# A change to a kernel

A Trainium2 kernel in Tile for eight cores. Each change is traced through the code before it is run; then its result is given, and at the end why.

## The inputs

From the reference program:

~~~python
D_MODEL = 1024
BATCH = 1
SEQ = 256
DEPTH = 2
N_A_LAYERS = DEPTH // 2
N_B_LAYERS = DEPTH - N_A_LAYERS
EPS = 1e-6
D_RNN = D_MODEL
RG_HEADS = 4
RG_BLOCK = D_RNN // RG_HEADS
CONV_W = 4
RG_C = 8.0
HEAD_DIM = 128
N_HEADS = D_MODEL // HEAD_DIM
D_ATT = N_HEADS * HEAD_DIM
MOBA_BLOCK = 256
MOBA_TOPK = 3
Q_CHUNK = 16
NEG_INF = -1e30
kernel_name = 'hawk_moba_yoco_hybrid'
_drawn_inputs = setup_float32
def setup_float32(seed: int = 0) -> dict:
    key = jax.random.key(0)
    ks = jax.random.split(key, 24)
    f32 = jnp.float32
    def nrm(k, shape, scale):
        return scale * jax.random.normal(k, shape, f32)
    a0 = jax.random.uniform(ks[12], (N_A_LAYERS, D_RNN), f32, 0.9, 0.999)
    s0 = a0 ** (1.0 / RG_C)
    return {
        'x': nrm(ks[0], (BATCH, SEQ, D_MODEL), 1.0),
        'c': nrm(ks[1], (BATCH, D_MODEL), 1.0),
        'mod_w': nrm(ks[2], (DEPTH, D_MODEL, 3 * D_MODEL), 0.5 * D_MODEL ** -0.5),
        'mod_b': nrm(ks[3], (DEPTH, 3 * D_MODEL), 0.02),
        'norm_g': 1.0 + nrm(ks[4], (DEPTH, D_MODEL), 0.02),
        'rg_w_in': nrm(ks[5], (N_A_LAYERS, D_MODEL, 2 * D_RNN), D_MODEL ** -0.5),
        'rg_conv_w': nrm(ks[6], (N_A_LAYERS, CONV_W, D_RNN), CONV_W ** -0.5),
        'rg_conv_b': nrm(ks[7], (N_A_LAYERS, D_RNN), 0.01),
        'rg_w_a': nrm(ks[8], (N_A_LAYERS, RG_HEADS, RG_BLOCK, RG_BLOCK), RG_BLOCK ** -0.5),
        'rg_b_a': nrm(ks[9], (N_A_LAYERS, D_RNN), 0.01),
        'rg_w_x': nrm(ks[10], (N_A_LAYERS, RG_HEADS, RG_BLOCK, RG_BLOCK), RG_BLOCK ** -0.5),
        'rg_b_x': nrm(ks[11], (N_A_LAYERS, D_RNN), 0.01),
        'rg_lambda': jnp.log(s0) - jnp.log1p(-s0),
        'rg_w_out': nrm(ks[13], (N_A_LAYERS, D_RNN, D_MODEL), D_RNN ** -0.5),
        'kv_norm_g': 1.0 + nrm(ks[14], (D_MODEL,), 0.02),
        'kv_mod_w': nrm(ks[15], (D_MODEL, 2 * D_MODEL), 0.5 * D_MODEL ** -0.5),
        'kv_mod_b': nrm(ks[16], (2 * D_MODEL,), 0.02),
        'w_kv': nrm(ks[17], (D_MODEL, 2 * D_ATT), D_MODEL ** -0.5),
        'att_w_in': nrm(ks[18], (N_B_LAYERS, D_MODEL, 2 * D_ATT), D_MODEL ** -0.5),
        'att_w_out': nrm(ks[19], (N_B_LAYERS, D_ATT, D_MODEL), D_ATT ** -0.5),
        'final_norm_g': 1.0 + nrm(ks[20], (D_MODEL,), 0.02),
    }
def setup_float32(seed=0):
    import zlib
    import numpy as np
    out = dict(_drawn_inputs(seed))
    spreads = {}
    factors = {'norm_g': 8.0,
     'rg_conv_b': 7.406,
     'rg_b_a': 8.0,
     'rg_b_x': 8.0,
     'kv_norm_g': 8.0,
     'kv_mod_b': 8.0,
     'final_norm_g': 2.957}
    for name, (base, spread) in spreads.items():
        noise = np.random.default_rng([zlib.crc32(name.encode()), seed]).standard_normal(out[name].shape)
        drawn = base * np.exp(spread * noise) if base else spread * noise
        out[name] = jnp.asarray(drawn.astype(out[name].dtype))
    for name, factor in factors.items():
        out[name] = (out[name] * factor).astype(out[name].dtype)
    return out
def setup_inputs():
    return {k: jnp.asarray(v).astype(jnp.bfloat16) for k, v in setup_float32(0).items()}
~~~

## The kernel

This version passes the check below.

~~~python
import concourse.bass as bass
from concourse import mybir
AF = mybir.ActivationFunctionType
ALU = mybir.AluOpType
AX = mybir.AxisListType
BF = mybir.dt.bfloat16
F32 = mybir.dt.float32
F16 = mybir.dt.float16
ALL = ("core_a", "core_b", "hbm")
G8 = [list(range(8))]
EPS = 1e-6
YS = 1.0 / 16
SC = 128.0 ** -0.5
QS = 1.0 / 64
def input_shard_spec():
    return {
        "c": (None, ALL),
        "mod_w": (None, ALL, None),
        "kv_mod_w": (ALL, None),
        "rg_conv_w": (None, None, ("core_a", "core_b")),
        "rg_conv_b": (None, ("core_a", "core_b")),
        "rg_w_a": (None, ("core_a", "core_b"), None, "hbm"),
        "rg_w_x": (None, ("core_a", "core_b"), None, "hbm"),
        "rg_b_a": (None, ALL),
        "rg_b_x": (None, ALL),
        "rg_lambda": (None, ALL),
        "rg_w_out": (None, None, ALL),
    }
def kernel(tc, ins, outs):
    nc = tc.nc
    with tc.tile_pool(name="sb", bufs=1) as sb, tc.tile_pool(
        name="ps", bufs=1, space=bass.MemoryType.PSUM
    ) as ps, tc.manual_schedule():
        _body(tc, nc, sb, ps, ins, outs)
def _body(tc, nc, sb, ps, ins, outs):
    V, S, P, T, Q = nc.vector, nc.scalar, nc.gpsimd, nc.tensor, nc.sync
    def st(name, shape, dt=BF):
        return sb.tile(list(shape), dt, name=name)
    def pt(name, shape, bank, dt=F32):
        return ps.tile(list(shape), dt, name=name, tag=f"b{bank}")
    def after(ins_, dep):
        tc.add_manual_dep(
            ins_.ins, dep.ins.name,
            mybir.DependencyInfo(mybir.DependencyClass.Sync, mybir.DependencyReason.DATA),
            reason="pace the loads",
        )
        return ins_
    cT = st("cT", [128, 1])
    wm0 = st("wm0", [128, 2048])
    xs = st("xs", [128, 2, 1024])
    prm = st("prm", [48, 128])
    prg = st("prg", [16, 128])
    prc = st("prc", [16, 128])
    prk = st("prk", [32, 128])
    wu = st("wu", [128, 8, 256])
    wg = st("wg", [128, 8, 128])
    wa = st("wa", [128, 2, 128])
    wx = st("wx", [128, 2, 128])
    wmr = st("wmr", [128, 6144])
    wo = st("wo", [128, 8, 128])
    wk = st("wk", [128, 4, 8, 128])
    w2 = st("w2", [128, 8, 1024])
    fg = st("fg", [128, 256])
    m0a = st("m0a", [128, 8, 16], F32)
    mra = st("mra", [128, 8, 40], F32)
    mga = st("mga", [128, 8, 8], F32)
    ya = [st(f"ya{h}", [128, 8, 128], F16) for h in range(2)]
    xa = st("xa", [128, 8, 2, 128], F16)
    sa = st("sa", [8, 2, 128])
    xr = st("xr", [128, 8, 32], F16)
    oa = st("oa", [128, 8, 32], F16)
    fa = st("fa", [128, 8, 256])
    Q.dma_start(out=cT[:], in_=ins["c"].rearrange("a p -> p a"))
    Q.dma_start(out=wm0[:], in_=ins["mod_w"][0, :, 0:2048])
    xv = ins["x"][0].rearrange("(t p) d -> p t d", p=128)
    for t in range(2):
        Q.dma_start(out=xs[:, t, :], in_=xv[:, t, :])
    P.dma_start(out=prm[0:48, :], in_=ins["mod_b"].rearrange("l (m p) -> (l m) p", p=128))
    S.dma_start(out=prg[:], in_=ins["norm_g"].rearrange("l (m p) -> (l m) p", p=128))
    S.preload_act_table_set("natural_log_exp_and_others")
    wz = st("wz", [128, 512])
    V.memset(wz[:], 0.0)
    ones = st("ones", [128, 128])
    V.memset(ones[:], 1.0)
    epsc = st("epsc", [128, 1], F32)
    V.memset(epsc[:], EPS)
    us = st("us", [128, 2, 260], F16)
    V.memset(us[:, :, 0:3], 0.0)
    ident = st("ident", [128, 128])
    P.affine_select(
        out=ident[:], in_=ones[:], pattern=[[1, 128]], compare_op=ALU.is_equal,
        fill=0.0, base=0, channel_multiplier=-1,
    )
    rows = {}
    at = 0
    for name, ap in (
        ("conv_w", ins["rg_conv_w"][0].rearrange("j (h p) -> (j h) p", p=128)),
        ("conv_b", ins["rg_conv_b"].rearrange("a (h p) -> (a h) p", p=128)),
        ("lam", ins["rg_lambda"]),
        ("b_a", ins["rg_b_a"]),
        ("b_x", ins["rg_b_x"]),
    ):
        n = ap.shape[0]
        rows[name] = (at, at + n)
        P.dma_start(out=prc[at : at + n, :], in_=ap[:, :])
        at += n
    nprc = at
    mkq = st("mkq", [128, 128])
    P.affine_select(
        out=mkq[:], in_=wz[:, 0:128], pattern=[[-1, 128]], compare_op=ALU.is_ge,
        fill=-1e30, base=0, channel_multiplier=1,
    )
    misc = pt("misc", [128, 512], 4)
    def warm(n, cols=256):
        for _ in range(n):
            T.matmul(misc[:, 256 : 256 + cols], lhsT=wz[:, 0:128], rhs=wz[:, 0:cols], start=True, stop=True)
    pid = Q.partition_id()
    vpid = V.partition_id()
    w_in = ins["rg_w_in"][0].rearrange("(k p) c -> p k c", p=128)
    def load_u(k):
        return Q.dma_start(out=wu[:, k : k + 4, :], in_=w_in[:, k : k + 4, bass.ds((pid // 2) * 256, 256)])
    load_u(0)
    warm(17)
    ce = st("ce", [128, 1], F32)
    V.tensor_scalar(ce[:], cT[:], -80.0, None, ALU.max)
    S.activation(ce[:], ce[:], AF.Exp, scale=-1.0)
    id8 = st("id8", [48, 48])
    V.tensor_scalar(id8[:], ident[0:48, 0:48], 0.125, None, ALU.mult)
    V.tensor_scalar(ce[:], ce[:], 1.0, None, ALU.add)
    V.reciprocal(ce[:], ce[:])
    cs = st("cs", [128, 1], F16)
    V.tensor_tensor(cs[:], ce[:], cT[:], ALU.mult)
    pr = st("pr", [128, 16], F32)
    ng = st("ng", [128, 16], F32)
    def par(name, a=0, b=None):
        lo, hi = rows[name]
        return pr[:, lo + a : (hi if b is None else lo + b)]
    cc_cm = tc.collective(
        replica_groups=G8,
        shared_outs=[t[:] for t in (m0a, mra, mga, ya[0], ya[1], xa, sa, xr, oa, fa)],
        sems=12,
    )
    with cc_cm as cc:
        sems = list(cc.sems)
        def ag(dst, src, pat="R p f -> S p R f", **kw):
            sem = sems.pop(0)
            inc = cc.remote_dma_broadcast_einops(dst, src, remote_sem=sem, repeat=pat, **kw)
            cc.wait_inc(sem, inc, acquire=[dst])
        def a2a(dst, src):
            sem = sems.pop(0)
            inc = cc.remote_dma_broadcast_einops(
                dst[:], src.rearrange("p (S s) -> p S s", S=8), remote_sem=sem, rearrange="R p S s -> S p R s")
            cc.wait_inc(sem, inc, acquire=[dst[:]])
        ngp = pt("ngp", [128, 16], 5)
        T.matmul(ngp[:], lhsT=prg[:], rhs=ident[0:16, 0:16], start=True, stop=True)
        V.tensor_copy(ng[:], ngp[:])
        T.matmul(misc[:, 128:144], lhsT=prm[0:48, :], rhs=id8[:, 0:16], start=True, stop=False)
        for m in range(16):
            mv = T.matmul(misc[:, 128 + m : 129 + m], lhsT=wm0[:, 128 * m : 128 * m + 128], rhs=cs[:], start=False, stop=(m == 15))
        m0s = st("m0s", [128, 16], F32)
        V.tensor_copy(m0s[:, 0:8], misc[:, 128:136])
        V.scalar_tensor_tensor(m0s[:, 8:16], misc[:, 136:144], 0.125, ng[:, 0:8], ALU.add, ALU.mult)
        ag(m0a[:], m0s[:])
        after(load_u(4), mv)
        Q.dma_start(out=wg[:], in_=w_in[:, :, bass.ds(pid * 128 + 1024, 128)])
        Q.dma_start(out=wa[:], in_=ins["rg_w_a"][0, 0].rearrange("(h p) c -> p h c", p=128))
        Q.dma_start(out=wx[:], in_=ins["rg_w_x"][0, 0].rearrange("(h p) c -> p h c", p=128))
        Q.dma_start(out=wmr[:, 0:1024], in_=ins["mod_w"][0, :, 2048:3072])
        Q.dma_start(out=wmr[:, 1024:3072], in_=ins["mod_w"][1, :, 0:2048])
        Q.dma_start(out=prk[0:16, :], in_=ins["kv_mod_b"].rearrange("(m p) -> m p", p=128))
        Q.dma_start(out=prk[16:24, :], in_=ins["kv_norm_g"].rearrange("(m p) -> m p", p=128))
        Q.dma_start(out=wmr[:, 3072:5120], in_=ins["kv_mod_w"][:, :])
        Q.dma_start(out=wo[:], in_=ins["rg_w_out"][0].rearrange("(p k) c -> p k c", k=8))
        w_qg = ins["att_w_in"][0].rearrange("(k p) (t c) -> p k t c", p=128, t=2)
        w_kv = ins["w_kv"].rearrange("(k p) (t c) -> p k t c", p=128, t=2)
        def load_k(i):
            src, t = ((w_qg, 0), (w_kv, 0), (w_kv, 1), (w_qg, 1))[i]
            return Q.dma_start(out=wk[:, i, :, :], in_=src[:, :, t, bass.ds(pid * 128, 128)])
        load_k(0)
        load_k(1)
        ss = st("ss", [128, 3], F32)
        sqj = st("sqj", [128, 2, 1024])
        S.activation(sqj[:, 0, :], xs[:, 0, :], AF.Square, accum_out=ss[:, 0:1])
        V.scalar_tensor_tensor(sqj[:, 1, 0:512], xs[:, 1, 0:512], 1.0, xs[:, 1, 0:512], ALU.mult, ALU.mult, accum_out=ss[:, 1:2])
        S.activation(sqj[:, 1, 512:1024], xs[:, 1, 512:1024], AF.Square, accum_out=ss[:, 2:3])
        V.tensor_tensor(ss[:, 1:2], ss[:, 1:2], ss[:, 2:3], ALU.add)
        xT = []
        for b in range(4):
            xT.append(pt(f"xT{b}", [128, 2, 256], b))
        for t in range(2):
            for k in range(8):
                T.matmul(xT[k // 2][:, k % 2, 128 * t : 128 * t + 128], lhsT=xs[:, t, 128 * k : 128 * k + 128],
                         rhs=ident[:], start=True, stop=True)
        prp = pt("prp", [128, 16], 6)
        T.matmul(prp[:, 0:nprc], lhsT=prc[0:nprc, :], rhs=ident[0:nprc, 0:nprc], start=True, stop=True)
        warm(4)
        m0 = st("m0", [128, 16], F32)
        V.tensor_reduce(m0[:], m0a[:].rearrange("p r m -> p m r"), AX.X, ALU.add)
        mh = st("mh", [128, 8], F16)
        V.tensor_copy(mh[:], m0[:, 0:8])
        rs = st("rs", [128, 2], F32)
        dg = st("dg", [128, 2, 128], F16)
        hT = [st(f"hT{k}", [128, 256], F16) for k in range(8)]
        def scale_h(k, eng):
            src = xT[k // 2][:, k % 2, :]
            if eng is V:
                V.tensor_scalar(hT[k][:], src, m0[:, 8 + k : 9 + k], None, ALU.mult)
            else:
                S.activation(hT[k][:], src, AF.Copy, scale=m0[:, 8 + k : 9 + k])
        y_ = st("spy", [128, 2], F32)
        sp = st("sp", [128, 1], F32)
        dgc = st("dgc", [128, 8, 128])
        cw = st("cw", [128, 2], F32)
        rsb = st("rsb", [128, 256], F32)
        cb = st("cb", [128, 2], F32)
        hb = st("hb", [128, 2], F32)
        scale_h(0, V)
        S.activation(rs[:], ss[:, 0:2], AF.Ln, scale=1.0 / 1024, bias=epsc[:])
        scale_h(1, S)
        S.activation(rs[:], rs[:], AF.Exp, scale=-0.5)
        scale_h(2, V)
        scale_h(3, S)
        V.tensor_copy(pr[:, 0:nprc], prp[:, 0:nprc])
        for t in range(2):
            V.tensor_scalar(dg[:, t, :], ident[:], rs[:, t : t + 1], None, ALU.mult)
        V.tensor_scalar(y_[:, 0:1], par("lam"), -1.0, None, ALU.mult)
        scale_h(5, S)
        scale_h(4, V)
        V.tensor_tensor(sp[:], y_[:, 0:1], par("lam"), ALU.min)
        scale_h(7, S)
        scale_h(6, V)
        for i in (1, 3, 5, 7):
            V.tensor_scalar(dgc[:, i, :], ident[:], par("conv_w", i, i + 1), None, ALU.mult)
        for i in (0, 2, 4):
            P.tensor_scalar(dgc[:, i, :], ident[:], par("conv_w", i, i + 1), None, ALU.mult)
        V.tensor_scalar(dgc[:, 6, :], ident[:], par("conv_w", 6, 7), None, ALU.mult)
        V.tensor_reduce(cw[:], pr[:, 0:8].rearrange("p (j h) -> p h j", h=2), AX.X, ALU.add)
        V.tensor_scalar(hb[:], pr[:, rows["b_a"][0] : rows["b_x"][1]], 0.5, None, ALU.mult)
        V.tensor_scalar(y_[:, 1:2], y_[:, 0:1], 0.0, None, ALU.max)
        up = [pt("upA", [128, 256], 5), pt("upB", [128, 256], 6)]
        gp = pt("gp", [128, 256], 7)
        rsp = pt("rsp", [128, 256], 0)
        bup = pt("bup", [128, 4], 1)
        for k in range(8):
            if k == 6:
                for t in range(2):
                    T.matmul(rsp[:, 128 * t : 128 * t + 128], lhsT=ones[:], rhs=dg[:, t, :], start=True, stop=True)
            for h in range(2):
                T.matmul(up[h][:], lhsT=wu[:, k, 128 * h : 128 * h + 128], rhs=hT[k][:], start=(k == 0), stop=(k == 7))
        S.activation(rsb[:], rsp[:], AF.Copy)
        S.activation(sp[:], sp[:], AF.Exp)
        S.activation(sp[:], sp[:], AF.Ln, bias=1.0)
        S.preload_act_table_set("exp_and_others")
        for h in range(2):
            for k in range(8):
                T.matmul(bup[:, h : h + 1], lhsT=wu[:, k, 128 * h : 128 * h + 128], rhs=mh[:, k : k + 1],
                         start=(k == 0), stop=(k == 7))
        for k in range(4):
            T.matmul(gp[:], lhsT=wg[:, k, :], rhs=hT[k][:], start=(k == 0), stop=False)
        for h in (1, 0):
            V.tensor_tensor(us[:, h, 3:259], up[h][:], rsb[:], ALU.mult)
            V.tensor_scalar(us[:, h, 0:3], bup[:, h : h + 1].to_broadcast([128, 3]), -1.0, None, ALU.mult)
        for h in (1, 0):
            V.scalar_tensor_tensor(cb[:, h : h + 1], cw[:, h : h + 1], bup[:, h : h + 1], par("conv_b", h, h + 1),
                                   ALU.mult, ALU.add)
        uc = st("uc", [128, 2, 256], F16)
        V.tensor_tensor(sp[:], sp[:], y_[:, 1:2], ALU.add)
        sp4 = st("sp4", [128, 1], F32)
        V.tensor_scalar(sp4[:], sp[:], -4.0, None, ALU.mult)
        cps = []
        for h in (1, 0):
            cp = pt(f"cp{h}", [128, 256], 2 + h)
            for j in range(4):
                T.matmul(cp[:], lhsT=dgc[:, 2 * j + h, :], rhs=us[:, h, j : j + 256], start=(j == 0), stop=(j == 3))
            cps.append(cp)
        S.activation(uc[:, 1, :], cps[0][:], AF.Identity, bias=cb[:, 1:2])
        V.tensor_scalar(uc[:, 0, :], cps[1][:], cb[:, 0:1], None, ALU.add)
        for k in range(4, 8):
            T.matmul(gp[:], lhsT=wg[:, k, :], rhs=hT[k][:], start=False, stop=(k == 7))
        bgp = pt("bgp", [128, 1], 0)
        for k in range(8):
            T.matmul(bgp[:], lhsT=wg[:, k, :], rhs=mh[:, k : k + 1], start=(k == 0), stop=(k == 7))
        gs_ = st("gs_", [128, 256], F32)
        bg = st("bg", [128, 2], F32)
        V.tensor_tensor(gs_[:], gp[:], rsb[:], ALU.mult)
        V.tensor_scalar(bg[:, 1:2], bgp[:], 0.5, None, ALU.mult)
        V.tensor_copy(bg[:, 0:1], bgp[:])
        rp = pt("rp", [128, 256], 5)
        ip = pt("ip", [128, 256], 6)
        T.matmul(rp[:], lhsT=wa[:, 1, :], rhs=uc[:, 1, :], start=True, stop=False)
        T.matmul(ip[:], lhsT=wx[:, 1, :], rhs=uc[:, 1, :], start=True, stop=False)
        T.matmul(rp[:], lhsT=wa[:, 0, :], rhs=uc[:, 0, :], start=False, stop=True)
        T.matmul(ip[:], lhsT=wx[:, 0, :], rhs=uc[:, 0, :], start=False, stop=True)
        tg = st("tg", [128, 256], F32)
        sg = st("sg", [128, 256], F32)
        tr = st("tr", [128, 256], F32)
        S.activation(tr[:], rp[:], AF.Tanh, scale=0.5, bias=hb[:, 0:1])
        ti = st("ti", [128, 256], F32)
        S.activation(ti[:], ip[:], AF.Tanh, scale=0.5, bias=hb[:, 1:2])
        aa = st("aa", [128, 256], F32)
        S.activation(aa[:], tr[:], AF.Exp, scale=sp4[:], bias=sp4[:])
        S.activation(tg[:], gs_[:], AF.Tanh, scale=0.5, bias=bg[:, 1:2])
        S.preload_act_table_set("sqrt_and_others")
        uo = st("uo", [128, 256], F32)
        V.scalar_tensor_tensor(
            uo[:], ti[:], 1.0, uc[:].rearrange("p h s -> p (h s)")[:, bass.ds((vpid % 2) * 256, 256)], ALU.add, ALU.mult
        )
        a2 = st("a2", [128, 256], F32)
        V.tensor_tensor(a2[:], aa[:], aa[:], ALU.mult)
        V.tensor_scalar(tg[:], tg[:], 1.0, None, ALU.add)
        V.scalar_tensor_tensor(sg[:], gs_[:], bg[:, 0:1], tg[:], ALU.add, ALU.mult)
        xo = st("xo", [128, 2, 128])
        V.tensor_copy(xo[:], xs[:, :, bass.ds(vpid * 128, 128)])
        sq = st("sq", [128, 256], F32)
        S.activation(sq[:], a2[:], AF.Sqrt, scale=-1.0, bias=1.0)
        S.preload_act_table_set("natural_log_exp_and_others")
        warm(8)
        pkp = pt("pkp", [128, 24], 2)
        T.matmul(pkp[:], lhsT=prk[0:24, :], rhs=ident[0:24, 0:24], start=True, stop=True)
        prkT = st("prkT", [128, 8], F32)
        V.tensor_copy(prkT[:], pkp[:, 16:24])
        T.matmul(misc[:, 32:56], lhsT=prm[0:48, :], rhs=id8[:, 16:40], start=True, stop=False)
        T.matmul(misc[:, 56:72], lhsT=prk[0:16, :], rhs=id8[0:16, 0:16], start=False, stop=False)
        for m in range(40):
            T.matmul(misc[:, 32 + m : 33 + m], lhsT=wmr[:, 128 * m : 128 * m + 128], rhs=cs[:], start=False, stop=(m == 39))
        bi = st("bi", [128, 256], F32)
        V.scalar_tensor_tensor(bi[:], uo[:], 0.5, sq[:], ALU.mult, ALU.mult)
        mrs = st("mrs", [128, 40], F32)
        V.tensor_copy(mrs[:], misc[:, 32:72])
        V.scalar_tensor_tensor(mrs[:, 16:24], misc[:, 48:56], 0.125, ng[:, 8:16], ALU.add, ALU.mult)
        V.scalar_tensor_tensor(mrs[:, 32:40], misc[:, 64:72], 0.125, prkT[:], ALU.add, ALU.mult)
        ag(mra[:], mrs[:])
        hs = st("hs", [128, 256], F32)
        ys = [st(f"ys{h}", [128, 128], F16) for h in range(2)]
        for h in range(2):
            sl = slice(128 * h, 128 * h + 128)
            V.tensor_tensor_scan(hs[:, sl], aa[:, sl], bi[:, sl], 0.0 if h == 0 else hs[:, 127:128], ALU.mult, ALU.add)
            yi = V.scalar_tensor_tensor(ys[h][:], hs[:, sl], 0.5 * YS, sg[:, sl], ALU.mult, ALU.mult)
            ag(ya[h][:], ys[h][:], "R (a b) f -> S (R a) b f", sizes={"b": 8})
        after(load_k(2), yi)
        xop = pt("xop", [128, 256], 3)
        for t in range(2):
            T.matmul(xop[:, 128 * t : 128 * t + 128], lhsT=xo[:, t, :], rhs=ident[:], start=True, stop=True)
        xoT = st("xoT", [128, 256], F32)
        S.activation(xoT[:], xop[:], AF.Copy)
        mr = st("mr", [128, 40], F32)
        V.tensor_reduce(mr[:], mra[:].rearrange("p r m -> p m r"), AX.X, ALU.add)
        mrb = st("mrb", [128, 40], F16)
        V.tensor_copy(mrb[:], mr[:])
        g0 = st("g0", [128, 1], F32)
        V.tensor_scalar(g0[:], mr[:, bass.ds(vpid, 1)], 1.0 / YS, None, ALU.mult)
        wks = st("wks", [128, 4, 8, 128], F16)
        SCOL = (16, 32, 32, 16)
        HCOL = (8, 24, 24, 8)
        def prescale(i, on_act):
            for k in range(8):
                m_ = mr[:, SCOL[i] + k : SCOL[i] + k + 1]
                if k in on_act:
                    S.activation(wks[:, i, k, :], wk[:, i, k, :], AF.Copy, scale=m_)
                else:
                    V.tensor_scalar(wks[:, i, k, :], wk[:, i, k, :], m_, None, ALU.mult)
        brp = pt("brp", [128, 512], 7)
        br = st("br", [1, 4, 128], F16)
        def bias_row(i):
            for k in range(8):
                T.matmul(brp[0:1, 128 * i : 128 * i + 128], lhsT=mrb[:, HCOL[i] + k : HCOL[i] + k + 1],
                         rhs=wk[:, i, k, :], start=(k == 0), stop=(k == 7))
        prescale(0, (1, 4, 6))
        warm(12)
        x1p = [pt("x1pA", [128, 128], 0), pt("x1pB", [128, 128], 1)]
        x1 = st("x1", [128, 256], F16)
        x1q = st("x1q", [128, 256])
        sqs = st("sqs", [1, 256])
        sqp = pt("sqp", [128, 256], 6)
        for h in range(2):
            sl = slice(128 * h, 128 * h + 128)
            for k in range(8):
                T.matmul(x1p[h][:], lhsT=wo[:, k, :], rhs=ya[h][:, k, :], start=(k == 0), stop=(k == 7))
            xi = V.scalar_tensor_tensor(x1[:, sl], x1p[h][:], g0[:], xoT[:, sl], ALU.mult, ALU.add)
            ag(xa[:, :, h, :], x1[:, sl])
            V.tensor_tensor(x1q[:, sl], x1[:, sl], x1[:, sl], ALU.mult)
        sqi = T.matmul(sqp[0:1, :], lhsT=ones[:, 0:1], rhs=x1q[:], start=True, stop=True)
        S.activation(sqs[:], sqp[0:1, :], AF.Copy)
        ag(sa[:].rearrange("p h s -> p (h s)"), sqs[:], "R p f -> S (R p) f")
        a2a(xr, x1[:])
        prescale(1, (1, 4, 6))
        bias_row(0)
        bias_row(1)
        S.activation(br[:, 0:2, :], brp[0:1, 0:256], AF.Copy)
        sco = pt("sco", [128, 3, 128], 0)
        T.matmul(sco[:, 0, :], lhsT=ident[:], rhs=mkq[:], start=True, stop=False)
        T.matmul(sco[:, 2, :], lhsT=ident[:], rhs=mkq[:], start=False, stop=False)
        after(load_k(3), sqi)
        Q.dma_start(out=wmr[:, 5120:6144], in_=ins["mod_w"][1, :, 2048:3072])
        w2v = ins["att_w_out"][0].rearrange("(k p) c -> p k c", p=128)
        for k in (0, 2, 4, 6):
            Q.dma_start(out=w2[:, k : k + 2, :], in_=w2v[:, k : k + 2, :])
        for j in range(4):
            Q.dma_start(
                out=fg[32 * j : 32 * j + 32, :],
                in_=ins["final_norm_g"][256 * j : 256 * j + 256].unsqueeze(0).to_broadcast([32, 256]),
            )
        def gate1():
            mgp = pt("mgp", [128, 8], 2)
            T.matmul(mgp[:], lhsT=prm[0:48, :], rhs=id8[:, 40:48], start=True, stop=False)
            for m in range(8):
                T.matmul(mgp[:, m : m + 1], lhsT=wmr[:, 5120 + 128 * m : 5248 + 128 * m], rhs=cs[:], start=False, stop=(m == 7))
            mgs = st("mgs", [128, 8], F32)
            V.tensor_copy(mgs[:], mgp[:])
            ag(mga[:], mgs[:])
        s1p = pt("s1p", [128, 256], 1)
        qp, kp, gp2 = pt("qp", [128, 256], 2), pt("kp", [128, 256], 3), pt("gp2", [128, 256], 5)
        vp = pt("vp", [128, 2, 128], 6)
        lnv = st("lnv", [128, 256], F32)
        r1b = st("r1b", [128, 256], F16)
        sd = st("sd", [1, 256], F16)
        qs, ks = st("qs", [128, 256], F16), st("ks", [128, 256], F16)
        vs = st("vs", [128, 2, 128], F16)
        g2 = st("g2", [128, 256], F32)
        rc = st("rc", [128, 2], F32)
        def xk(k):
            return xa[:, k, :, :].rearrange("p h s -> p (h s)")
        prescale(2, (1, 4, 6))
        for k in range(8):
            T.matmul(qp[:], lhsT=wks[:, 0, k, :], rhs=xk(k), start=(k == 0), stop=False)
        T.matmul(s1p[:], lhsT=ones[0:8, :], rhs=sa[:].rearrange("p h s -> p (h s)"), start=True, stop=True)
        for k in range(8):
            T.matmul(kp[:], lhsT=wks[:, 1, k, :], rhs=xk(k), start=(k == 0), stop=False)
        bias_row(2)
        for t in range(2):
            for k in range(8):
                T.matmul(vp[:, t, :], lhsT=xa[:, k, t, :], rhs=wks[:, 2, k, :], start=(k == 0 and t == 0), stop=False)
        S.activation(lnv[:], s1p[:], AF.Ln, scale=1.0 / 1024, bias=epsc[:])
        S.activation(sd[:], lnv[0:1, :], AF.Exp, scale=0.5)
        S.activation(r1b[:], lnv[:], AF.Exp, scale=-0.5)
        T.matmul(kp[:], lhsT=br[0:1, 1, :], rhs=sd[:], start=False, stop=True)
        T.matmul(qp[:], lhsT=br[0:1, 0, :], rhs=sd[:], start=False, stop=True)
        S.activation(qs[:], qp[:], AF.Copy, scale=QS)
        V.tensor_tensor(ks[:], kp[:], r1b[:], ALU.mult)
        for t in range(2):
            T.matmul(misc[:, t : t + 1], lhsT=r1b[0:1, 128 * t : 128 * t + 128], rhs=ones[0:1, 0:1], start=True, stop=True)
        V.tensor_copy(rc[:], misc[:, 0:2])
        rq = st("rq", [128, 2], F32)
        V.tensor_scalar(rq[:], rc[:], SC / QS, None, ALU.mult)
        S.activation(br[:, 2, :], brp[0:1, 256:384], AF.Copy)
        for t in range(2):
            T.matmul(vp[:, t, :], lhsT=sd[:, 128 * t : 128 * t + 128], rhs=br[0:1, 2, :], start=False, stop=(t == 1))
        for t in range(2):
            S.activation(vs[:, t, :], vp[:, t, :], AF.Copy, scale=rc[:, t : t + 1])
        T.matmul(sco[:, 1, :], lhsT=qs[:, 128:256], rhs=ks[:, 0:128], start=False, stop=False)
        T.matmul(sco[:, 2, :], lhsT=qs[:, 128:256], rhs=ks[:, 128:256], start=False, stop=False)
        T.matmul(sco[:, 0, :], lhsT=qs[:, 0:128], rhs=ks[:, 0:128], start=False, stop=True)
        bias_row(3)
        prescale(3, (1, 4, 6))
        S.activation(br[:, 3, :], brp[0:1, 384:512], AF.Copy)
        for k in range(8):
            T.matmul(gp2[:], lhsT=wks[:, 3, k, :], rhs=xk(k), start=(k == 0), stop=False)
        T.matmul(gp2[:], lhsT=br[0:1, 3, :], rhs=sd[:], start=False, stop=True)
        nm = st("nm", [128, 2], F32)
        ls = st("ls", [128, 2], F32)
        pe = st("pe", [128, 3, 128])
        V.tensor_reduce(nm[:, 1:2], sco[:, 1:3, :], AX.XY, ALU.max, negate=True)
        V.tensor_reduce(nm[:, 0:1], sco[:, 0, :], AX.X, ALU.max, negate=True)
        for t in (1, 0):
            V.tensor_tensor(nm[:, t : t + 1], nm[:, t : t + 1], rq[:, t : t + 1], ALU.mult)
        S.activation(pe[:, 1:3, :], sco[:, 1:3, :], AF.Exp, scale=rq[:, 1:2], bias=nm[:, 1:2], accum_out=ls[:, 1:2])
        S.activation(pe[:, 0, :], sco[:, 0, :], AF.Exp, scale=rq[:, 0:1], bias=nm[:, 0:1], accum_out=ls[:, 0:1])
        S.preload_act_table_set("exp_and_others")
        V.tensor_tensor(g2[:], gp2[:], r1b[:], ALU.mult)
        tg2 = st("tg2", [128, 256], F32)
        S.activation(tg2[:], g2[:], AF.Tanh, scale=0.5)
        li = st("li", [128, 2], F32)
        V.reciprocal(li[:], ls[:])
        dl = st("dl", [128, 2, 128])
        for t in range(2):
            V.tensor_scalar(dl[:, t, :], ident[:], li[:, t : t + 1], None, ALU.mult)
        gate1()
        pTp = pt("pTp", [128, 3, 128], 1)
        for i, t in ((0, 0), (1, 1), (2, 1)):
            T.matmul(pTp[:, i, :], lhsT=pe[:, i, :], rhs=dl[:, t, :], start=True, stop=True)
        pT = st("pT", [128, 3, 128])
        sg2 = st("sg2", [128, 256], F32)
        V.scalar_tensor_tensor(sg2[:], tg2[:], 1.0, g2[:], ALU.add, ALU.mult)
        V.tensor_copy(pT[:], pTp[:])
        op = pt("op", [128, 256], 7)
        T.matmul(op[:], lhsT=vs[:, 0, :], rhs=pT[:, 0:2, :], start=True, stop=False)
        T.matmul(op[:, 128:256], lhsT=vs[:, 1, :], rhs=pT[:, 2, :], start=False, stop=True)
        og = st("og", [128, 256], F16)
        V.scalar_tensor_tensor(og[:], op[:], 0.5 * YS, sg2[:], ALU.mult, ALU.mult)
        a2a(oa, og[:])
        S.preload_act_table_set("natural_log_exp_and_others")
        xrp = pt("xrp", [128, 256], 3)
        for j in range(4):
            for kk in range(2):
                T.matmul(xrp[32 * j : 32 * j + 32, 128 * kk : 128 * kk + 128], lhsT=xr[:, 2 * j + kk, :], rhs=ident[:],
                         start=True, stop=True, tile_position=(0, 32 * j))
        xrs = st("xrs", [128, 256], F32)
        S.activation(xrs[:], xrp[:], AF.Copy)
        blk = st("blk", [128, 4, 32], F32)
        blk1 = st("blk1", [128, 32], F32)
        V.tensor_reduce(blk1[:], ident[:].rearrange("p (a c) -> p c a", a=4), AX.X, ALU.add)
        for a in range(4):
            V.tensor_copy(blk[:, a, :], blk1[:])
        mg = st("mg", [128, 8], F16)
        mgf = st("mgf", [128, 8], F32)
        V.tensor_reduce(mgf[:], mga[:].rearrange("p r m -> p m r"), AX.X, ALU.add)
        V.tensor_copy(mg[:], mgf[:])
        gbp = pt("gbp", [128, 256], 5)
        for j in range(4):
            for kk in range(2):
                c0 = 2 * j + kk
                T.matmul(gbp[32 * j : 32 * j + 32, 128 * kk : 128 * kk + 128],
                         lhsT=mg[:, c0 : c0 + 1].to_broadcast([128, 32]), rhs=ident[:], start=True, stop=True,
                         tile_position=(0, 32 * j))
        gb = st("gb", [128, 256], F32)
        S.activation(gb[:], gbp[:], AF.Copy, scale=1.0 / YS)
        warm(10)
        fp = pt("fp", [128, 256], 2)
        for k in range(8):
            for j in range(4):
                T.matmul(fp[32 * j : 32 * j + 32, :], lhsT=oa[:, k, :], rhs=w2[:, k, 256 * j : 256 * j + 256],
                         start=(k == 0), stop=(k == 7), tile_position=(0, 32 * j))
        x2 = st("x2", [128, 256], F32)
        V.tensor_tensor(x2[:], fp[:], gb[:], ALU.mult)
        V.tensor_tensor(x2[:], x2[:], xrs[:], ALU.add)
        x2q = st("x2q", [128, 256])
        s2 = st("s2", [128, 1], F32)
        S.activation(x2q[:], x2[:], AF.Square, accum_out=s2[:])
        T.matmul(misc[:, 200:201], lhsT=blk[:].rearrange("p a c -> p (a c)"), rhs=s2[:], start=True, stop=True)
        r2 = st("r2", [128, 1], F32)
        S.activation(r2[:], misc[:, 200:201], AF.Ln, scale=1.0 / 1024, bias=epsc[:])
        S.activation(r2[:], r2[:], AF.Exp, scale=-0.5)
        ob = st("ob", [128, 256])
        V.scalar_tensor_tensor(ob[:], x2[:], r2[:], fg[:], ALU.mult, ALU.mult)
        ag(fa[:], ob[:])
    outv = outs[0][0].rearrange("(r s) (j c) -> j s r c", s=32, j=4)
    for j in range(4):
        (Q if j % 2 == 0 else S).dma_start(out=outv[j], in_=fa[32 * j : 32 * j + 32, :, :])
~~~

## The check

Each version is built for the chip and then run in the instruction-level simulator with its race detector on. The run must end, and the outputs must be finite and agree with the reference within bounds. A version can fail by a data race, a semaphore race, a deadlock, NaN or inf, wrong values, a read of memory that it has not written, or a refusal by the build. The simulator fills memory that was never written with NaN and refuses most reads of bytes that still belong to an earlier tile. Tile gives a tile its slot at its first write; tiles of one tag take their slots in the order in which the code first writes them, while other ready work may be reordered; a deadlock over slots is found when the kernel is built.

## Change 1, to the kernel above

~~~diff
--- before.py
+++ after.py
@@ -70,6 +70,17 @@
     xr = st("xr", [128, 8, 32], F16)
     oa = st("oa", [128, 8, 32], F16)
     fa = st("fa", [128, 8, 256])
+    with tc.collective(
+        replica_groups=G8,
+        shared_outs=[t[:] for t in (m0a, mra, mga, ya[0], ya[1], xa, sa, xr, oa, fa)],
+        sems=12,
+    ) as cc:
+        _rest(**locals())
+    outv = outs[0][0].rearrange("(r s) (j c) -> j s r c", s=32, j=4)
+    for j in range(4):
+        (Q if j % 2 == 0 else S).dma_start(out=outv[j], in_=fa[32 * j : 32 * j + 32, :, :])
+def _rest(tc, nc, sb, ps, ins, outs, V, S, P, T, Q, st, pt, after, cT, wm0, xs, prm, prg, prc, prk, wu, wg, wa, wx,
+          wmr, wo, wk, w2, fg, m0a, mra, mga, ya, xa, sa, xr, oa, fa, cc):
     Q.dma_start(out=cT[:], in_=ins["c"].rearrange("a p -> p a"))
     Q.dma_start(out=wm0[:], in_=ins["mod_w"][0, :, 0:2048])
     xv = ins["x"][0].rearrange("(t p) d -> p t d", p=128)
@@ -135,12 +146,7 @@
     def par(name, a=0, b=None):
         lo, hi = rows[name]
         return pr[:, lo + a : (hi if b is None else lo + b)]
-    cc_cm = tc.collective(
-        replica_groups=G8,
-        shared_outs=[t[:] for t in (m0a, mra, mga, ya[0], ya[1], xa, sa, xr, oa, fa)],
-        sems=12,
-    )
-    with cc_cm as cc:
+    if True:
         sems = list(cc.sems)
         def ag(dst, src, pat="R p f -> S p R f", **kw):
             sem = sems.pop(0)
@@ -178,6 +184,7 @@
             return Q.dma_start(out=wk[:, i, :, :], in_=src[:, :, t, bass.ds(pid * 128, 128)])
         load_k(0)
         load_k(1)
+        load_k(2)
         ss = st("ss", [128, 3], F32)
         sqj = st("sqj", [128, 2, 1024])
         S.activation(sqj[:, 0, :], xs[:, 0, :], AF.Square, accum_out=ss[:, 0:1])
@@ -214,21 +221,21 @@
         rsb = st("rsb", [128, 256], F32)
         cb = st("cb", [128, 2], F32)
         hb = st("hb", [128, 2], F32)
+        S.activation(rs[:], ss[:, 0:2], AF.Ln, scale=1.0 / 1024, bias=epsc[:])
+        S.activation(rs[:], rs[:], AF.Exp, scale=-0.5)
         scale_h(0, V)
-        S.activation(rs[:], ss[:, 0:2], AF.Ln, scale=1.0 / 1024, bias=epsc[:])
-        scale_h(1, S)
-        S.activation(rs[:], rs[:], AF.Exp, scale=-0.5)
-        scale_h(2, V)
+        scale_h(2, S)
+        scale_h(1, V)
         scale_h(3, S)
         V.tensor_copy(pr[:, 0:nprc], prp[:, 0:nprc])
         for t in range(2):
             V.tensor_scalar(dg[:, t, :], ident[:], rs[:, t : t + 1], None, ALU.mult)
         V.tensor_scalar(y_[:, 0:1], par("lam"), -1.0, None, ALU.mult)
-        scale_h(5, S)
+        scale_h(6, S)
         scale_h(4, V)
         V.tensor_tensor(sp[:], y_[:, 0:1], par("lam"), ALU.min)
         scale_h(7, S)
-        scale_h(6, V)
+        scale_h(5, V)
         for i in (1, 3, 5, 7):
             V.tensor_scalar(dgc[:, i, :], ident[:], par("conv_w", i, i + 1), None, ALU.mult)
         for i in (0, 2, 4):
@@ -241,12 +248,13 @@
         gp = pt("gp", [128, 256], 7)
         rsp = pt("rsp", [128, 256], 0)
         bup = pt("bup", [128, 4], 1)
-        for k in range(8):
-            if k == 6:
+        ORD = (0, 2, 1, 3, 6, 4, 7, 5)
+        for k in ORD:
+            if k == 7:
                 for t in range(2):
                     T.matmul(rsp[:, 128 * t : 128 * t + 128], lhsT=ones[:], rhs=dg[:, t, :], start=True, stop=True)
             for h in range(2):
-                T.matmul(up[h][:], lhsT=wu[:, k, 128 * h : 128 * h + 128], rhs=hT[k][:], start=(k == 0), stop=(k == 7))
+                T.matmul(up[h][:], lhsT=wu[:, k, 128 * h : 128 * h + 128], rhs=hT[k][:], start=(k == 0), stop=(k == 5))
         S.activation(rsb[:], rsp[:], AF.Copy)
         S.activation(sp[:], sp[:], AF.Exp)
         S.activation(sp[:], sp[:], AF.Ln, bias=1.0)
@@ -337,7 +345,7 @@
             V.tensor_tensor_scan(hs[:, sl], aa[:, sl], bi[:, sl], 0.0 if h == 0 else hs[:, 127:128], ALU.mult, ALU.add)
             yi = V.scalar_tensor_tensor(ys[h][:], hs[:, sl], 0.5 * YS, sg[:, sl], ALU.mult, ALU.mult)
             ag(ya[h][:], ys[h][:], "R (a b) f -> S (R a) b f", sizes={"b": 8})
-        after(load_k(2), yi)
+        after(load_k(3), yi)
         xop = pt("xop", [128, 256], 3)
         for t in range(2):
             T.matmul(xop[:, 128 * t : 128 * t + 128], lhsT=xo[:, t, :], rhs=ident[:], start=True, stop=True)
@@ -366,7 +374,7 @@
                 T.matmul(brp[0:1, 128 * i : 128 * i + 128], lhsT=mrb[:, HCOL[i] + k : HCOL[i] + k + 1],
                          rhs=wk[:, i, k, :], start=(k == 0), stop=(k == 7))
         prescale(0, (1, 4, 6))
-        warm(12)
+        warm(10)
         x1p = [pt("x1pA", [128, 128], 0), pt("x1pB", [128, 128], 1)]
         x1 = st("x1", [128, 256], F16)
         x1q = st("x1q", [128, 256])
@@ -376,9 +384,9 @@
             sl = slice(128 * h, 128 * h + 128)
             for k in range(8):
                 T.matmul(x1p[h][:], lhsT=wo[:, k, :], rhs=ya[h][:, k, :], start=(k == 0), stop=(k == 7))
-            xi = V.scalar_tensor_tensor(x1[:, sl], x1p[h][:], g0[:], xoT[:, sl], ALU.mult, ALU.add)
+            V.scalar_tensor_tensor(x1[:, sl], x1p[h][:], g0[:], xoT[:, sl], ALU.mult, ALU.add)
             ag(xa[:, :, h, :], x1[:, sl])
-            V.tensor_tensor(x1q[:, sl], x1[:, sl], x1[:, sl], ALU.mult)
+        V.tensor_tensor(x1q[:], x1[:], x1[:], ALU.mult)
         sqi = T.matmul(sqp[0:1, :], lhsT=ones[:, 0:1], rhs=x1q[:], start=True, stop=True)
         S.activation(sqs[:], sqp[0:1, :], AF.Copy)
         ag(sa[:].rearrange("p h s -> p (h s)"), sqs[:], "R p f -> S (R p) f")
@@ -390,8 +398,7 @@
         sco = pt("sco", [128, 3, 128], 0)
         T.matmul(sco[:, 0, :], lhsT=ident[:], rhs=mkq[:], start=True, stop=False)
         T.matmul(sco[:, 2, :], lhsT=ident[:], rhs=mkq[:], start=False, stop=False)
-        after(load_k(3), sqi)
-        Q.dma_start(out=wmr[:, 5120:6144], in_=ins["mod_w"][1, :, 2048:3072])
+        after(Q.dma_start(out=wmr[:, 5120:6144], in_=ins["mod_w"][1, :, 2048:3072]), sqi)
         w2v = ins["att_w_out"][0].rearrange("(k p) c -> p k c", p=128)
         for k in (0, 2, 4, 6):
             Q.dma_start(out=w2[:, k : k + 2, :], in_=w2v[:, k : k + 2, :])
@@ -426,36 +433,32 @@
         T.matmul(s1p[:], lhsT=ones[0:8, :], rhs=sa[:].rearrange("p h s -> p (h s)"), start=True, stop=True)
         for k in range(8):
             T.matmul(kp[:], lhsT=wks[:, 1, k, :], rhs=xk(k), start=(k == 0), stop=False)
-        bias_row(2)
-        for t in range(2):
-            for k in range(8):
-                T.matmul(vp[:, t, :], lhsT=xa[:, k, t, :], rhs=wks[:, 2, k, :], start=(k == 0 and t == 0), stop=False)
         S.activation(lnv[:], s1p[:], AF.Ln, scale=1.0 / 1024, bias=epsc[:])
         S.activation(sd[:], lnv[0:1, :], AF.Exp, scale=0.5)
         S.activation(r1b[:], lnv[:], AF.Exp, scale=-0.5)
         T.matmul(kp[:], lhsT=br[0:1, 1, :], rhs=sd[:], start=False, stop=True)
         T.matmul(qp[:], lhsT=br[0:1, 0, :], rhs=sd[:], start=False, stop=True)
+        bias_row(2)
         S.activation(qs[:], qp[:], AF.Copy, scale=QS)
+        prescale(3, (1, 4, 6))
         V.tensor_tensor(ks[:], kp[:], r1b[:], ALU.mult)
         for t in range(2):
             T.matmul(misc[:, t : t + 1], lhsT=r1b[0:1, 128 * t : 128 * t + 128], rhs=ones[0:1, 0:1], start=True, stop=True)
         V.tensor_copy(rc[:], misc[:, 0:2])
         rq = st("rq", [128, 2], F32)
         V.tensor_scalar(rq[:], rc[:], SC / QS, None, ALU.mult)
-        S.activation(br[:, 2, :], brp[0:1, 256:384], AF.Copy)
-        for t in range(2):
-            T.matmul(vp[:, t, :], lhsT=sd[:, 128 * t : 128 * t + 128], rhs=br[0:1, 2, :], start=False, stop=(t == 1))
-        for t in range(2):
-            S.activation(vs[:, t, :], vp[:, t, :], AF.Copy, scale=rc[:, t : t + 1])
         T.matmul(sco[:, 1, :], lhsT=qs[:, 128:256], rhs=ks[:, 0:128], start=False, stop=False)
         T.matmul(sco[:, 2, :], lhsT=qs[:, 128:256], rhs=ks[:, 128:256], start=False, stop=False)
         T.matmul(sco[:, 0, :], lhsT=qs[:, 0:128], rhs=ks[:, 0:128], start=False, stop=True)
+        S.activation(br[:, 2, :], brp[0:1, 256:384], AF.Copy)
+        for t in range(2):
+            for k in range(8):
+                T.matmul(vp[:, t, :], lhsT=xa[:, k, t, :], rhs=wks[:, 2, k, :], start=(k == 0 and t == 0), stop=False)
+        for t in range(2):
+            T.matmul(vp[:, t, :], lhsT=sd[:, 128 * t : 128 * t + 128], rhs=br[0:1, 2, :], start=False, stop=(t == 1))
         bias_row(3)
-        prescale(3, (1, 4, 6))
-        S.activation(br[:, 3, :], brp[0:1, 384:512], AF.Copy)
         for k in range(8):
             T.matmul(gp2[:], lhsT=wks[:, 3, k, :], rhs=xk(k), start=(k == 0), stop=False)
-        T.matmul(gp2[:], lhsT=br[0:1, 3, :], rhs=sd[:], start=False, stop=True)
         nm = st("nm", [128, 2], F32)
         ls = st("ls", [128, 2], F32)
         pe = st("pe", [128, 3, 128])
@@ -465,23 +468,27 @@
             V.tensor_tensor(nm[:, t : t + 1], nm[:, t : t + 1], rq[:, t : t + 1], ALU.mult)
         S.activation(pe[:, 1:3, :], sco[:, 1:3, :], AF.Exp, scale=rq[:, 1:2], bias=nm[:, 1:2], accum_out=ls[:, 1:2])
         S.activation(pe[:, 0, :], sco[:, 0, :], AF.Exp, scale=rq[:, 0:1], bias=nm[:, 0:1], accum_out=ls[:, 0:1])
+        S.activation(br[:, 3, :], brp[0:1, 384:512], AF.Copy)
+        T.matmul(gp2[:], lhsT=br[0:1, 3, :], rhs=sd[:], start=False, stop=True)
+        for t in range(2):
+            S.activation(vs[:, t, :], vp[:, t, :], AF.Copy, scale=rc[:, t : t + 1])
         S.preload_act_table_set("exp_and_others")
+        li = st("li", [128, 2], F32)
+        V.reciprocal(li[:], ls[:])
+        dl = st("dl", [128, 2, 128])
+        for t in range(2):
+            V.tensor_scalar(dl[:, t, :], ident[:], li[:, t : t + 1], None, ALU.mult)
         V.tensor_tensor(g2[:], gp2[:], r1b[:], ALU.mult)
         tg2 = st("tg2", [128, 256], F32)
         S.activation(tg2[:], g2[:], AF.Tanh, scale=0.5)
-        li = st("li", [128, 2], F32)
-        V.reciprocal(li[:], ls[:])
-        dl = st("dl", [128, 2, 128])
-        for t in range(2):
-            V.tensor_scalar(dl[:, t, :], ident[:], li[:, t : t + 1], None, ALU.mult)
         gate1()
         pTp = pt("pTp", [128, 3, 128], 1)
         for i, t in ((0, 0), (1, 1), (2, 1)):
             T.matmul(pTp[:, i, :], lhsT=pe[:, i, :], rhs=dl[:, t, :], start=True, stop=True)
         pT = st("pT", [128, 3, 128])
+        V.tensor_copy(pT[:], pTp[:])
         sg2 = st("sg2", [128, 256], F32)
         V.scalar_tensor_tensor(sg2[:], tg2[:], 1.0, g2[:], ALU.add, ALU.mult)
-        V.tensor_copy(pT[:], pTp[:])
         op = pt("op", [128, 256], 7)
         T.matmul(op[:], lhsT=vs[:, 0, :], rhs=pT[:, 0:2, :], start=True, stop=False)
         T.matmul(op[:, 128:256], lhsT=vs[:, 1, :], rhs=pT[:, 2, :], start=False, stop=True)
@@ -489,18 +496,6 @@
         V.scalar_tensor_tensor(og[:], op[:], 0.5 * YS, sg2[:], ALU.mult, ALU.mult)
         a2a(oa, og[:])
         S.preload_act_table_set("natural_log_exp_and_others")
-        xrp = pt("xrp", [128, 256], 3)
-        for j in range(4):
-            for kk in range(2):
-                T.matmul(xrp[32 * j : 32 * j + 32, 128 * kk : 128 * kk + 128], lhsT=xr[:, 2 * j + kk, :], rhs=ident[:],
-                         start=True, stop=True, tile_position=(0, 32 * j))
-        xrs = st("xrs", [128, 256], F32)
-        S.activation(xrs[:], xrp[:], AF.Copy)
-        blk = st("blk", [128, 4, 32], F32)
-        blk1 = st("blk1", [128, 32], F32)
-        V.tensor_reduce(blk1[:], ident[:].rearrange("p (a c) -> p c a", a=4), AX.X, ALU.add)
-        for a in range(4):
-            V.tensor_copy(blk[:, a, :], blk1[:])
         mg = st("mg", [128, 8], F16)
         mgf = st("mgf", [128, 8], F32)
         V.tensor_reduce(mgf[:], mga[:].rearrange("p r m -> p m r"), AX.X, ALU.add)
@@ -514,7 +509,19 @@
                          tile_position=(0, 32 * j))
         gb = st("gb", [128, 256], F32)
         S.activation(gb[:], gbp[:], AF.Copy, scale=1.0 / YS)
-        warm(10)
+        xrp = pt("xrp", [128, 256], 3)
+        for j in range(4):
+            for kk in range(2):
+                T.matmul(xrp[32 * j : 32 * j + 32, 128 * kk : 128 * kk + 128], lhsT=xr[:, 2 * j + kk, :], rhs=ident[:],
+                         start=True, stop=True, tile_position=(0, 32 * j))
+        warm(5)
+        xrs = st("xrs", [128, 256], F32)
+        S.activation(xrs[:], xrp[:], AF.Copy)
+        blk = st("blk", [128, 4, 32], F32)
+        blk1 = st("blk1", [128, 32], F32)
+        V.tensor_reduce(blk1[:], ident[:].rearrange("p (a c) -> p c a", a=4), AX.X, ALU.add)
+        for a in range(4):
+            V.tensor_copy(blk[:, a, :], blk1[:])
         fp = pt("fp", [128, 256], 2)
         for k in range(8):
             for j in range(4):
@@ -533,6 +540,3 @@
         ob = st("ob", [128, 256])
         V.scalar_tensor_tensor(ob[:], x2[:], r2[:], fg[:], ALU.mult, ALU.mult)
         ag(fa[:], ob[:])
-    outv = outs[0][0].rearrange("(r s) (j c) -> j s r c", s=32, j=4)
-    for j in range(4):
-        (Q if j % 2 == 0 else S).dma_start(out=outv[j], in_=fa[32 * j : 32 * j + 32, :, :])
~~~

### Trace

1. The hunks in order.
   - The collective opens early in `_body`, before the first load. The rest moves into `_rest(**locals())`, and the output DMAs stay in `_body` after the `with`.
   - `cc_cm` becomes `if True:`.
   - `load_k(2)` is issued early.
   - The `Ln`/`Exp` on `rs` lead, and the `scale_h` calls are redistributed.
   - The `up` loop runs in `ORD`, with `rsp` at k == 7 and stop at k == 5.
   - `load_k(3)` follows `yi`.
   - `warm(12)` becomes 10.
   - `x1q` is made by one operation, and `xi` is dropped.
   - The `wmr` tail load waits for `sqi`.
   - `bias_row(2)`, the `vp` group, `prescale(3)`, the `br` copies, `vs`, `gp2`'s closing matmul, `dl` and `pT` are reordered (banks 0, 5, 6, 7, 1).
   - `xrp`/`blk` go behind `gbp`/`gb` (banks 3, 5), and `warm(10)` becomes 5.

2. Does the call bind? At the call, the locals of `_body` are its six arguments, `V, S, P, T, Q`, `st, pt, after`, the tiles `cT` to `fa`, and `cc`. `outv` and `j` are assigned only later, and comprehension variables do not stay. The signature names tc…outs, V…Q, st, pt, after, cT, wm0, xs, prm, prg, prc, prk, wu, wg, wa, wx, wmr, wo, wk, w2, fg, m0a, mra, mga, ya, xa, sa, xr, oa, fa, cc. The two sets are equal. The tail in `_body` uses `outs`, `Q`, `S` and `fa`, all held there.

3. Does the early collective break the receive buffers or semaphores? The ten shared tiles are created above it and are the same list. Nothing in the moved preamble writes them; the loads go to `cT`, `wm0`, `xs`, `prm`, `prg`, `prc` and `wu`. Users of `sems` in order are m0a, mra, ya0, ya1, xa0, xa1, sa, xr, mga, oa, fa. That is 11 of 12, one each, so no semaphore serves two waits. What the entry and exit emit is not printed. The final DMAs read `fa` after the `with`, as they did before.

4. Space: no tile is added or resized, so the sum is unchanged.

5. `scale_h` coverage: V takes 0, 1, 4, 5 and S takes 2, 3, 6, 7, so each `hT[k]` is written once. Does S's first `Ln` read an unfinished `ss`? `ss[:, 1:2]` is finished by V's add, earlier on V, and that read carries a tracked dependency. The loaded table set has both ln and exp, as the Trainium skill states under its table sets for ScalarE, and Copy is filler in every set.

6. The `up` loop by hand.
   - First trip k = 0: start is true on banks 5 and 6, and each holds one group, so no second clear falls on an open sum.
   - Trips k = 2, 1, 3, 6, 4 accumulate.
   - At k = 7, `rsp` is written, then the k = 7 products.
   - Last trip k = 5 has stop. All eight indices occur once.

   `wu` 0–3 comes from `load_u(0)` and 4–7 from `load_u(4)`.

7. Slot cycle there? `upB` (bank 6) needs `prp` released by V's `pr` copy, which stands after V's `scale_h(0)` and `scale_h(1)`. Neither of these waits for `up`. `rsp` (bank 0) needs `xT0` released by `scale_h(0)` and `scale_h(1)`, both on V ahead of `dg`. `bup` (bank 1) needs `scale_h(2)` and `scale_h(3)` on S, ahead of S's `rsb`. `cp1` and `cp0` (banks 3, 2) need scales 6, 7 and 4, 5, all issued earlier. Every arrow points backward.

8. Loads: `wk[:, 2]` has no earlier reader or writer. `load_k(3)` waits for `yi`, which depends on no load behind it on Q. The `wmr[:, 5120:6144]` load waits for `sqi`, whose inputs `wo` and `xo` come from loads ahead on Q, and `ya` from the broadcasts of `ys`, which need no load behind it. `w2` and `fg` stand behind it and are needed only at the end. `prescale(3)` reads `wk[:, 3]`, written by `load_k(3)` far above it. No queue loop arises.

9. `x1q[:]` now reads all of `x1` after both halves are written on V. The two `ag(xa…)` calls only read `x1`. `xi` has no other use in the printed code.

10. `brp` in bank 7: does a start in `bias_row(2)` or `bias_row(3)` destroy an open sum? Each row's eight matmuls run from start to stop before the next row. The clear removes bits, not data, as the Trainium skill says of the zero region in PSUM, so row 2 at columns 256:384 survives row 3's start. Does T write row 3 while S reads row 2? The S copy `br[:, 2, :]` is printed before `bias_row(3)` on the same tile, and same-bank pairs of two engines are serialized. In addition T's `vp` closing matmul consumes `br[0:1, 2, :]` before `bias_row(3)`.

11. Waiting across engines in that part.
    - T order: qp, s1p, kp, closings with `sd`, `bias_row(2)`, misc, sco, vp, vp closing, `bias_row(3)`, gp2, gp2 closing.
    - S order: lnv, sd, r1b, qs, its share of prescale 3, br2, pe twice, br3, vs.
    - V order: its share of prescale 3, ks, rc, rq, nm, li, dl, g2.

    sco waits for qs and ks, which wait only for qp, kp and r1b. br2 waits for `bias_row(2)`, already earlier on T. pe waits for nm from sco and rq. br3 waits for `bias_row(3)`, whose T predecessors need only br2. gp2's closing waits for br3; g2 waits for that, and tg2 on S comes after. No loop.

12. Accumulation in the moved groups. In `vp`, t = 0, k = 0 starts; t = 1, k = 0 meets cleared bits and overwrites; the last is t = 1 with stop, and both `vs` reads follow it. In bank 0, `sco` started with the mask on parts 0 and 2; the part 1 write meets a clear bit and overwrites; no start intervenes in bank 0. `gp2` keeps start at k = 0, and its closing row comes before g2's read. `misc` in bank 4 has no open sum when columns 0:2 start.

13. The tail. `dl` depends on `ls` from both exps, printed earlier. `gate1` takes bank 2 after qs read qp; `pTp` takes bank 1 after lnv; `op` takes bank 7 after br3 read `brp`. `pT` then `sg2` on V both precede `og`. Does T stall for ever on `gbp`, now ahead of `xrp`? It needs `mg`, from `mga`, whose send was issued in `gate1` before `oa`'s, and each core sends it without needing `xrp`. `xrp` takes bank 3 after ks. `xrs`, `gb` and `blk` are all written before `x2` and the `misc[:, 200:201]` matmul read them. `warm(5)` touches only misc columns 256:512, which nobody reads.

14. Values: the sums are the same terms in another order, and the `sd` and `rq` arithmetic is unchanged.

15. Weighing: no fault was found in the printed lines. The riskiest access is `bias_row(3)` writing bank 7 near S's row 2 read, closed by the `vp` closing matmul that consumes `br[0:1, 2, :]` first. The remaining doubt lies in the unprinted entry of the collective around the preamble. The forecast is a pass.

Verdict before the run: it passes the check (chance of passing: 88 in 100).

### Result

The version passed the check.

## Why change 1 passed

A near version read memory that it had not written, or went out of bounds:

~~~text
concourse.bass_interp.WorkerFailure: Worker process crashed during simulation: 1 (exit code 1), 2 (exit code 1), 3 (exit code 1), 4 (exit code 1), 5 (exit code 1), 6 (exit code 1), 8 (exit code 1)
Worker 1 raised RuntimeError: Attempt to read data for sbuf tensor br_509 (id: 89) accessed memory that's uninitialized
(The other workers' errors are in this exception's `raised`, and on stderr.)
~~~

From that version to this one:

~~~diff
--- before.py
+++ after.py
@@ -460,5 +460,4 @@
         for k in range(8):
             T.matmul(gp2[:], lhsT=wks[:, 3, k, :], rhs=xk(k), start=(k == 0), stop=False)
-        T.matmul(gp2[:], lhsT=br[0:1, 3, :], rhs=sd[:], start=False, stop=True)
         nm = st("nm", [128, 2], F32)
         ls = st("ls", [128, 2], F32)
@@ -471,4 +470,5 @@
         S.activation(pe[:, 0, :], sco[:, 0, :], AF.Exp, scale=rq[:, 0:1], bias=nm[:, 0:1], accum_out=ls[:, 0:1])
         S.activation(br[:, 3, :], brp[0:1, 384:512], AF.Copy)
+        T.matmul(gp2[:], lhsT=br[0:1, 3, :], rhs=sd[:], start=False, stop=True)
         for t in range(2):
             S.activation(vs[:, t, :], vp[:, t, :], AF.Copy, scale=rc[:, t : t + 1])
~~~

The place most likely to break was the closing matmul of `gp2`, `T.matmul(gp2[:], lhsT=br[0:1, 3, :], rhs=sd[:], start=False, stop=True)`. It reads slice 3 of `br`. The only line that writes that slice is `S.activation(br[:, 3, :], brp[0:1, 384:512], AF.Copy)`. The change moves this copy below the two `pe` exponentials.

In the near version the matmul stayed above `nm`, ahead of the copy in program order. A dependency runs from an earlier write to a later read, so the read had no producer to wait for. The simulator stopped with "Attempt to read data for sbuf tensor br_509 ... accessed memory that's uninitialized". The message names the tensor, not the slice. Slice 3 follows from the diff, since the place of that matmul is all that differs.

In this version the matmul stands directly after the copy, so it waits for it. `g2`, which reads `gp2[:]`, still comes later. `bias_row(3)` fills `brp` columns 384:512 before the copy, and the `vp` closing row reads slice 2 only after `S.activation(br[:, 2, :], brp[0:1, 256:384], AF.Copy)`. The deciding rule, a write before its read in program order, comes from the code and the message.

The trace in hindsight. Steps 11 and 12 decided it: "gp2's closing waits for br3; g2 waits for that", and the closing row "comes before g2's read". Step 15 named a different access as the riskiest, the bank 7 write of `bias_row(3)`. That was a milder risk, already closed in step 10. Recounted: eleven semaphores of twelve, eight indices in `ORD`, seven tiles loaded ahead of the collective's old place, matching step 3's list. Step 3 left the collective's entry and exit open, as unprinted, and step 15 carried that doubt; the passing run settles it for the simulator only. A chip run of this version is not run.

To carry over. When a copy that fills one slice of a tile is moved later, check that every reader of that slice is moved below it in program order, since a read placed above its only write gets no dependency and takes unwritten bytes.
